# A change to a kernel

A Trainium2 kernel in raw Bass. Each change is traced through the code before it is run; then its result is given, and at the end why.

## The inputs

From the reference program:

~~~python
D_MODEL = 1024
BATCH = 1
SEQ = 256
DEPTH = 2
CONV_WIDTH = D_MODEL // 2
CONV_HEADS = 8
CONV_K = 3
POOL_WIDTH = D_MODEL // 2
POOL_WINDOWS = (2, 4, 8, 16)
POOL_GROUPS = len(POOL_WINDOWS)
POOL_GROUP_DIM = POOL_WIDTH // POOL_GROUPS
MIX_WIDTH = CONV_WIDTH + POOL_WIDTH
IN_COLS = 4 * CONV_WIDTH + 2 * POOL_WIDTH
NORM_EPS = 1e-6
N_MIXERS = 4
HEAD_DIM = 64
Q_BLOCK = 128
D_FF = 2816
EPS = 1e-6
NEG = -1e30
FORCE = 1e9
NSA_HQ = 16
NSA_HKV = 4
CMP_BLOCK = 32
CMP_STRIDE = 16
CMP_HIDDEN = 256
SEL_BLOCK = 64
SEL_TOPK = 16
NSA_WINDOW = 512
NSA_IN = NSA_HQ * HEAD_DIM + 6 * NSA_HKV * HEAD_DIM + 3 * NSA_HQ
DIFF_H = 8
DIFF_IN = 3 * DIFF_H * 2 * HEAD_DIM
GDN_H = 8
GDN_DK = 128
GDN_DV = 128
GDN_CONV = 4
GDN_CHUNK = 64
GDN_QKV = GDN_H * (2 * GDN_DK + GDN_DV)
GDN_IN = GDN_QKV + 2 * GDN_H + GDN_H * GDN_DV
SWA_HQ = 16
SWA_HKV = 4
SWA_WINDOW = 128
SWA_IN = (SWA_HQ + 2 * SWA_HKV) * HEAD_DIM
f32 = jnp.float32
_drawn_inputs = setup_inputs
def setup_inputs(seed=0):
    out = dict(first_inputs(seed))
    for name, value in second_inputs(seed + 1).items():
        if name != "x":
            out[name + "_2"] = value
    return out
def setup_inputs(seed=0):
    import zlib
    import numpy as np
    out = dict(_drawn_inputs(seed))
    spreads = {}
    factors = {'g_post': 2.785,
     'ffn1_norm_2': 5.364,
     'mix_norm_2': 3.338,
     'ffn2_norm_2': 6.351,
     'nsa_q_norm_2': 8.0,
     'nsa_k_norm_2': 8.0,
     'nsa_cmp_pos_2': 8.0,
     'diff_q_norm_2': 5.885,
     'diff_k_norm_2': 7.162,
     'diff_subln_2': 7.621}
    for name, (base, spread) in spreads.items():
        noise = np.random.default_rng([zlib.crc32(name.encode()), seed]).standard_normal(out[name].shape)
        drawn = base * np.exp(spread * noise) if base else spread * noise
        out[name] = __import__('jax').numpy.asarray(drawn.astype(out[name].dtype))
    for name, factor in factors.items():
        out[name] = (out[name] * factor).astype(out[name].dtype)
    return out
~~~

## The kernel

This version passes the check below. Parts that the changes do not touch are left out, as marked.

~~~python
import math
from contextlib import ExitStack
import concourse.bass as bass
from concourse import mybir
from concourse.alu_op_type import AluOpType as ALU
F32 = mybir.dt.float32
F32R = mybir.dt.float32r
I32 = mybir.dt.int32
ACT = mybir.ActivationFunctionType
AX = mybir.AxisListType
P = 128
T = 256
TT = T // P
D = 1024
# ... lines 15 to 22 left out
DH = 64
HQ = 16
HKV = 4
# ... lines 26 to 28 left out
NCMP = T // 16 - 1
NSA_IN = HQ * DH + 6 * HKV * DH + 3 * HQ
# ... lines 31 to 34 left out
SPL = 3
LEAD = SPL - 1
CH = 2048
CC = 256
# ... lines 39 to 44 stand in the diff
CONV_FFN = {0: 2, 1: 5, 2: 6, 3: 9}
CONV_NSA, CONV_NSA_O, CONV_DIFF, CONV_DIFF_O = 3, 4, 7, 8
OUT_BLK, OUT_NSA, OUT_DIFF = (0, 1), 3, 6
OUT_FFN = {0: 2, 1: 4, 2: 5, 3: 7}
class Tally:
    def __init__(self, sem):
        self.sem, self.n, self.it, self.per = sem, 0, None, 0
    def add(self, ins):
# ... lines 53 to 86 left out
def two_blocks_kernel(nc, a, out):
    ctx = ExitStack()
    with ctx:
        def sb(name, shape, dt=F32):
            return ctx.enter_context(nc.sbuf_tensor(name, shape, dt))
# ... lines 92 to 94 left out
        xn = sb("xn", [P, TT, D])
        proj = sb("proj", [P, 2 * 3072])
# ... lines 97 to 103 left out
        bias = sb("bias", [P, HQ, T])
        wpool = bias[:, 0:4, :].rearrange("p (l g) n -> p l (g n)", l=2).rearrange("p l (g n) -> p l g n", g=4)
        gate_row = bias[:, 4:8, :].rearrange("p h n -> p (h n)")
        bias_c = sb("bias_c", [P, TT, HQ, NCMP])
        dist = sb("dist", [P, T])
# ... lines 109 to 116 stand in the diff
        lam = sb("lam", [P, 4, DH])
# ... lines 118 to 127 left out
        stat = sb("stat", [P, 64])
        rs = sb("rs", [P, 64])
# ... lines 130 to 133 left out
        scratch = sb("scratch", [P, 2048])
# ... lines 135 to 140 stand in the diff
        z1 = pool_a
        v1 = scratch[:, 0:1024].rearrange("p (g t) -> p g t", t=T)
        silu_a = region[:, 4096:5120].rearrange("p (b n) -> p b n", b=2)
        sact = region[:, 5120:5632]
# ... lines 145 to 151 stand in the diff
        cmp_hi, cmp_lo = (v.rearrange("p k t -> p (k t)")[:, 0:1920]
# ... lines 153 to 158 left out
        kcn = cmp_small[0:HKV * NCMP, 0:2 * DH].rearrange("p (c d) -> p c d", c=2)
        kblk = cmp_small[:, 2 * DH:2 * DH + 2 * HKV * NCMP].rearrange("p (h m) -> p h m", h=HKV)
# ... lines 161 to 172 stand in the diff
        params_landed = sem("params_landed")
# ... lines 174 to 182 left out
        cols_ready = sem("cols_ready")
# ... lines 184 to 193 left out
        turned = sem("turned")
        feat_hi = sem("feat_hi")
        feat_ready = sem("feat_ready")
        proj_ready = sem("proj_ready")
# ... lines 198 to 203 left out
        dve_step = sem("dve_step")
# ... lines 205 to 207 left out
        cmpr_ready = sem("cmpr_ready")
# ... lines 209 to 221 left out
        qsq_ready = sem("qsq_ready")
        sq_free = sem("sq_free")
        qn_ready = sem("qn_ready")
        qk_turned = sem("qk_turned")
# ... lines 226 to 229 left out
        scored = sem("scored")
        probs = sem("probs")
        mixed = sem("mixed")
        probs_turned = sem("probs_turned")
        pT_act = sem("pT_act")
        pT_dve = sem("pT_dve")
        pv_ps = sem("pv_ps")
        combined = sem("combined")
# ... lines 238 to 240 left out
        w_at = {items[r][1:]: w for w, r in enumerate(w_raw)}
# ... lines 242 to 328 left out
            def step(ins):
                pool.wait_ge(pool_step, steps.add(ins))
# ... lines 331 to 395 left out
        att_steps = nsa_steps + diff_steps
        NA = len(att_steps)
        pj = proj[:, 0:TT * NSA_IN].rearrange("p (t n) -> p t n", t=TT)
        vblk = pj[0:8 * NCMP, :, 1024:1536]
        pd = proj[:, :].rearrange("p (t n) -> p t n", t=TT)
        pf = proj[:, :].rearrange("p (k t) -> p k t", t=T)
        twice = xn.rearrange("p t (b h c d) -> p t b h c d", b=2, h=HKV, c=2)
# ... lines 403 to 408 left out
        def nk(step):
            return NCMP if step[0] == "cmp" else P * (step[2] + 1)
        @block.scalar
        def _(act):
            steps = Tally(act_step)
            def step(ins):
                act.wait_ge(act_step, steps.value(steps.add(ins)))
# ... lines 416 to 423 left out
            def split_to(w):
                while split_at[0] <= min(w, NW - 1):
                    split_hi(split_at[0], n=size(items[w_raw[split_at[0]]]))
                    split_at[0] += 1
            def sumsq(n_x, n_ss):
                for tt in range(TT):
                    act.wait_ge(x_ready, 2 * n_x + tt + 1)
                    step(nc.scalar.activation(scratch[:, tt * D:(tt + 1) * D], x[:, tt, :], ACT.Square,
                                              accum_out=stat[:, tt:tt + 1]))
# ... lines 433 to 464 left out
            def evict(n, w, dst, func=ACT.Copy, width=None):
# ... lines 466 to 469 left out
                nc.scalar.activation(dst, src, func).then_inc(proj_ready, 1)
# ... lines 471 to 473 left out
            for l in range(2):
                if l == 0:
                    act.wait_ge(x_landed, 16)
                    for tt in range(TT):
                        step(nc.scalar.activation(scratch[:, tt * D:(tt + 1) * D], x[:, tt, :], ACT.Square,
                                                  accum_out=stat[:, tt:tt + 1]))
# ... lines 480 to 486 stand in the diff
                    w = w_at[("in1", l, c)]
                    split_to(w + LEAD)
# ... lines 489 to 495 left out
                for tt in range(TT):
# ... lines 497 to 500 left out
                    act.sem_inc(ss_ready, 1)
# ... lines 502 to 508 left out
            def turn_out(n, dst, gain, who):
# ... lines 510 to 531 stand in the diff
                            act.wait_ge(pv_ps, j - 1)
                        if s[0] == "cmp":
                            nc.scalar.activation(pT[0:8 * NCMP, j % 2, 0:T], acc[0:8 * NCMP, 4, 0:T], ACT.Copy)\
                              .then_inc(pT_act, 1)
# ... lines 536 to 547 stand in the diff
                        ins = nc.scalar.activation(
                            twice[:, tt, c - 4], acc[:, n % 4, tt * T:(tt + 1) * T].rearrange("p (h d) -> p h d", d=DH)
                            .unsqueeze(2).to_broadcast([P, HKV, 2, DH]), ACT.Copy)
                    ins.then_inc(proj_ready, 1)
# ... lines 552 to 563 left out
            split_to(w_at[("cmp", 0, 0)] + LEAD)
# ... lines 565 to 578 stand in the diff
            for kv in range(2):
                act.wait_ge(chunk_used, w_at[("cmp", kv, 1)] + 1)
                nc.scalar.activation(cmp_gt[:, kv, :], acc[0:HKV * NCMP, 4 + kv, 0:CMP_HIDDEN],
                                     ACT.Gelu_apprx_tanh).then_inc(gelu_ready, 1)
            def evict_heads(rnd, b):
                act.wait_ge(qk_turned, 4 * rnd + b + 1)
# ... lines 585 to 595 left out
            step(nc.scalar.activation(otmp[0:HKV * NCMP, 0:DH], acc[0:HKV * NCMP, 4, 0:DH], ACT.Square,
                                      accum_out=stat[0:HKV * NCMP, 4:5]))
            act.sem_inc(cmpk_sq, 1)
            act.wait_ge(cmpv_ps, 1)
            nc.scalar.activation(v60, acc[0:HKV * NCMP, 5, 0:DH], ACT.Copy).then_inc(cmp_sb, 1)
# ... lines 601 to 603 left out
            for e in range(2):
                half = slice(e * DH, (e + 1) * DH)
                nc.scalar.activation(kblk[half, :, e * NCMP:(e + 1) * NCMP],
                                     acc[half, 4, P:P + HKV * NCMP].rearrange("p (h n) -> p h n", h=HKV), ACT.Copy,
                                     scale=colB[half, B_NK:B_NK + 1]).then_inc(cmp_sb, 1)
# ... lines 609 to 615 left out
            to_features(CONV_DIFF, hT_hi, scale=lambda kt: colA[:, A_MIX + KD + kt:A_MIX + KD + kt + 1])
# ... lines 617 to 631 stand in the diff
                                     scale=gcol).then_inc(qk_act, 1)
            act.wait_ge(gexp_ready, 2)
            nc.scalar.activation(lam_s[:, 2:4], lam_s[:, 0:2], ACT.Exp).then_inc(gexp_ready, 1)
            attention(NS, NA)
            for tt in range(TT):
                act.wait_ge(combined, NA)
                nc.scalar.activation(scratch[:, tt * D:(tt + 1) * D], xn[:, tt, :], ACT.Square).then_inc(osq_ready, 1)
# ... lines 639 to 643 left out
        def _(dve):
            steps = Tally(dve_step)
            def step(ins):
                dve.wait_ge(dve_step, steps.value(steps.add(ins)))
# ... lines 648 to 673 left out
            def stream_to(w):
                end = w_raw[min(w, NW - 1)] + 1
                while raw_at[0] < end:
                    r = raw_at[0]
                    if items[r][0] == "ada":
                        accumulate_ada(r, items[r][1], items[r][2])
                    else:
                        split_lo(r, size(items[r]), w_raw.index(r))
                    raw_at[0] += 1
            def rsqrt(dst, src, n, inv_n, parts=P):
                m, u, v, h = (t[0:parts, 0:n] for t in (nt0, nt1, nt2, nt3))
                step(nc.vector.tensor_scalar(m, src, inv_n, EPS, ALU.mult, ALU.add))
                step(nc.vector.tensor_scalar(h, m, -0.5, None, ALU.mult))
                step(nc.vector.tensor_scalar(u.bitcast(I32), m.bitcast(I32), 1, None, ALU.logical_shift_right))
                step(nc.vector.tensor_scalar(v.bitcast(I32), u.bitcast(I32), -1.0, float(0x5F3759DF), ALU.mult,
                                             ALU.add))
                for i in range(3):
                    if n == 1:
                        step(nc.vector.scalar_tensor_tensor(out=u, in0=v, scalar=h, in1=v, op0=ALU.mult, op1=ALU.mult))
                    else:
                        step(nc.vector.tensor_tensor(u, v, v, ALU.mult))
                        step(nc.vector.tensor_tensor(u, u, h, ALU.mult))
                    step(nc.vector.scalar_tensor_tensor(out=dst if i == 2 else v, in0=u, scalar=1.5, in1=v,
                                                        op0=ALU.add, op1=ALU.mult))
            def normalise(n_ss, tiles=range(TT)):
                for tt in tiles:
                    dve.wait_ge(ss_ready, n_ss + tt + 1)
                    rsqrt(rs[:, tt:tt + 1], stat[:, tt:tt + 1], 1, 1.0 / D)
                    nc.vector.tensor_scalar(xn[:, tt, :], x[:, tt, :], rs[:, tt:tt + 1], None, ALU.mult)\
                      .then_inc(xn_ready, 1)
# ... lines 704 to 756 left out
            def ada_chunks(n):
                for _ in range(n):
                    accumulate_ada(raw_at[0], 0, items[raw_at[0]][2])
# ... lines 760 to 765 stand in the diff
            dve.sem_inc(colsd_ready, 1)
            nc.vector.memset(otmp[:, 0:1], 0.0).then_inc(gated, 1)
            def modulation(l, part):
                dve.wait_ge(mod_ps, 2 * l + part + 1)
                if part == 0:
# ... lines 771 to 775 left out
                    dve.sem_inc(diag_ready, 1)
                else:
# ... lines 778 to 785 left out
                    dve.sem_inc(diag_ready, 2)
            def pooling(l):
# ... lines 788 to 798 left out
                dve.sem_inc(pooled_ready, 1)
# ... lines 800 to 813 left out
            n_ss = 0
            x_updates = 0
# ... lines 816 to 828 stand in the diff
                for kt in range(KD):
# ... lines 830 to 833 left out
                for n, c in enumerate(IN1_ORDER):
# ... lines 835 to 848 left out
                    if n == 2:
                        dve.wait_ge(proj_ready, n_proj + 2)
                        pooling(l)
                    if n == 6:
                        dve.wait_ge(proj_ready, n_proj + 6)
                        conv(l)
                    if n == 8:
                        dve.wait_ge(proj_ready, n_proj + 8)
# ... lines 857 to 865 left out
                    if n == 10:
                        dve.wait_ge(proj_ready, n_proj + 10)
                        step(nc.vector.tensor_tensor(v1[:, :, :], v1[:, :, :], pf[:, 12:16, :], ALU.mult))
                for hf in range(2):
                    dve.wait_ge(proj_ready, n_proj + 11 + hf)
# ... lines 871 to 879 left out
                for tt in range(TT):
                    dve.wait_ge(ss_ready, n_ss + tt + 1)
# ... lines 882 to 885 left out
                    nc.vector.tensor_tensor(x[:, tt, :], x[:, tt, :], xn[:, tt, :], ALU.add).then_inc(x_ready, 1)
# ... lines 887 to 889 left out
            def ffn_all(q, n_ss):
                normalise(n_ss)
                g0 = gain_of[q]
# ... lines 893 to 908 stand in the diff
                                                         bias_c[:, s[2]], ALU.add))
                            step(nc.vector.tensor_reduce(out=nmax[:, b, :], in_=flat, axis=AX.X, op=ALU.max))
                            nc.vector.tensor_tensor(flat, flat, nmax[:, b, :].unsqueeze(2).to_broadcast([P, HQ, n]),
                                                    ALU.subtract).then_inc(scored, 1)
                        else:
# ... lines 914 to 928 left out
                            flat = sc[:, b, 0:4 * n].rearrange("p (m n) -> p m n", m=4)
                            nc.vector.tensor_reduce(out=nmax[:, b, 0:4], in_=flat, axis=AX.X, op=ALU.max,
                                                    negate=True).then_inc(scored, 1)
                    if first < i <= last:
                        j = i - 1
                        s = att_steps[j]
# ... lines 935 to 948 stand in the diff
                            for h in range(2):
                                step(nc.vector.tensor_scalar(pv[:, 2 + h, :], pv[:, 2 + h, :], ps[:, 2 + h:3 + h],
                                                             None, ALU.mult))
                                ins = nc.vector.scalar_tensor_tensor(out=pv[:, h, :], in0=pv[:, h, :],
                                                                     scalar=ps[:, h:h + 1], in1=pv[:, 2 + h, :],
                                                                     op0=ALU.mult, op1=ALU.add)
# ... lines 955 to 1010 stand in the diff
            n_ss += 2
            to_features(CONV_NSA, hT_hi_f, hT_lo, scale=lambda kt: colA[:, A_MIX + kt:A_MIX + kt + 1])
            for n, c in enumerate(NSA_ORDER):
                stream_to(w_at[("nsa", c)] + LEAD)
                if n == 4:
# ... lines 1016 to 1022 left out
                    for kv in range(2):
                        kv_v = kcT[:, kv].rearrange("p h (n m r) -> p m h n r", m=8, r=2)
                        for mh in range(2):
# ... lines 1026 to 1028 left out
                            step(nc.vector.tensor_tensor(
                                dst, src, pos.unsqueeze(2).unsqueeze(3).to_broadcast([P, 8, HKV, NCMP]), ALU.add))
# ... lines 1031 to 1060 stand in the diff
                dve.wait_ge(qk_turned, 4 * rnd + b + 1)
                dst = (qT if rnd == 0 else kT)[:, 2 * b:2 * b + 2, :]
# ... lines 1063 to 1077 left out
            for f in range(2):
                shape = [8 * NCMP, 8, DH]
                nc.vector.tensor_tensor(
                    vblk[:, f, :].rearrange("p (m d) -> p m d", d=DH),
                    acc[0:8 * NCMP, 7, f * DH:(f + 1) * DH].unsqueeze(1).to_broadcast(shape),
                    vmask[:, :].unsqueeze(2).to_broadcast(shape), ALU.mult).then_inc(vblk_ready, 1)
            dve.wait_ge(bias_ready, 1)
            attention(0, NS)
            for tt in range(TT):
                dve.sem_inc(xn_ready, 1)
# ... lines 1088 to 1096 left out
            n_ss += 2
# ... lines 1098 to 1116 stand in the diff
                                        ALU.mult).then_inc(qk_dve, 1)
# ... lines 1118 to 1121 left out
            for tt in range(TT):
                dve.wait_ge(osq_ready, tt + 1)
                step(nc.vector.tensor_reduce(out=stat[:, 8 * tt:8 * tt + 8],
                                             in_=scratch[:, tt * D:(tt + 1) * D].rearrange("p (g d) -> p g d", d=P),
                                             axis=AX.X, op=ALU.add))
            rsqrt(rs[:, 0:16], stat[:, 0:16], 16, 1.0 / P)
            for tt in range(TT):
                ov = xn[:, tt, :].rearrange("p (h d) -> p h d", d=P)
                ro = rs[:, 8 * tt:8 * tt + 8].unsqueeze(2).to_broadcast([P, DIFF_H, P])
                nc.vector.tensor_tensor(ov, ov, ro, ALU.mult).then_inc(xn_ready, 1)
# ... lines 1132 to 1137 left out
        def _(pe):
# ... lines 1139 to 1148 left out
            def cols_by_tokens(w, bank, it=0, first=None):
# ... lines 1150 to 1152 left out
                for ft in range(2):
                    o = acc[:, bank, ft * T:(ft + 1) * T]
                    cs = slice(ft * P, (ft + 1) * P)
                    for kt in range(KD):
                        if first is not None and ft == 0 and kt % 2 == 0:
                            pe.wait_ge(feat_ready, 8 * first + kt + 2)
# ... lines 1159 to 1162 left out
            def tokens_by_cols(w, bank, n=CC, first=None):
# ... lines 1164 to 1166 left out
                for tt in range(TT):
                    o = acc[:, bank, tt * T:tt * T + n]
                    ts = slice(tt * P, (tt + 1) * P)
                    for kt in range(KD):
                        if first is not None and tt == 0 and kt % 2 == 0:
                            pe.wait_ge(feat_ready, 8 * first + kt + 2)
# ... lines 1173 to 1193 left out
            pe.wait_ge(consts_ready, 2)
            pe.wait_ge(c_landed, 16)
            nc.tensor.transpose(acc[:, 7, 0:KD], rowsC[:, :], ident[0:KD, 0:KD]).then_inc(c_ps, 1)
            pe.wait_ge(params_landed, 16 * N_PARAMS)
            nc.tensor.transpose(acc[:, 0, 0:A_N], rowsA[0:A_N, :], ident[0:A_N, 0:A_N])
            nc.tensor.transpose(acc[:, 1, 0:B_N], rowsB[0:B_N, :], ident[0:B_N, 0:B_N]).then_inc(cols_ready, 1)
            def sum_modulation(l, part):
                pe.wait_ge(ada_ready, 2 * l + part)
                b = 0 if (l, part) == (1, 0) else 6
                for j in (range(0, 16) if part == 0 else range(16, 24)):
# ... lines 1204 to 1206 left out
            for r in range(8):
                pe.wait_ge(raw_done, r + 1)
# ... lines 1209 to 1215 stand in the diff
            for l in range(2):
                if l:
                    turn(l)
                for n, c in enumerate(IN1_ORDER):
                    w = w_at[("in1", l, c)]
                    chunk_ready(w)
                    if n >= 4:
                        pe.wait_ge(proj_ready, n_proj + n - 3)
# ... lines 1224 to 1278 left out
            def scores(i):
# ... lines 1280 to 1291 left out
                for m in range(4):
# ... lines 1293 to 1298 left out
                    else:
                        tt, h = s[2], 4 * s[1] + m
                        e, slot = m % 2, m // 2
                        br = 0 if s[0] == "sel" else 4
# ... lines 1303 to 1305 left out
                    ins = nc.tensor.matmul(o, q, k, start=True, stop=True)
# ... lines 1307 to 1313 stand in the diff
                        ins = nc.tensor.transpose(acc[0:8 * NCMP, 4, f * P:(f + 1) * P],
# ... lines 1315 to 1322 left out
                ins.then_inc(probs_turned, 1)
            def values(i):
                s = att_steps[i]
                b = i % 2
                O = acc[:, 6 + i % 2, :]
# ... lines 1328 to 1332 left out
                else:
                    blocks = s[2] + 1
                    diff = s[0] == "diff"
# ... lines 1336 to 1345 left out
                            ins = nc.tensor.matmul(o, pT[:, b, at:at + P], v, start=kt == 0, stop=kt == blocks - 1)
# ... lines 1347 to 1359 stand in the diff
                            n_mixed += 1
                            pe.wait_ge(mixed, n_mixed)
                        if j > first:
                            pe.wait_ge(pT_act, mapsA[j][0])
# ... lines 1364 to 1371 stand in the diff
                            pe.wait_ge(pT_dve, n_dve)
                        if att_steps[j][0] == "cmp":
                            pe.wait_ge(combined, j)
                        elif j >= first + 2:
                            pe.wait_ge(combined, j - 1)
# ... lines 1377 to 1380 left out
            for n, c in enumerate(NSA_ORDER):
                w = w_at[("nsa", c)]
                chunk_ready(w)
                if n >= 4:
                    pe.wait_ge(proj_ready, n_proj + n - 3)
                tokens_by_cols(w, n % 4, NGATE if c == 10 else CC, first=CONV_NSA if n == 0 else None)
                if n == 3:
                    for kv in range(2):
                        pe.wait_ge(proj_ready, n_proj + kv + 1)
# ... lines 1390 to 1398 left out
            pe.wait_ge(cmpr_ready, 2)
# ... lines 1400 to 1414 left out
            def turn_heads(src, bank, pair, tt):
                return nc.tensor.transpose(acc[:, bank, (pair % 2) * T + tt * P:(pair % 2) * T + tt * P + P], src,
                                           ident[:, :])
# ... lines 1418 to 1472 left out
            for n in range(12):
                w = w_at[("diff", n)]
                chunk_ready(w)
                if n >= 4:
                    pe.wait_ge(proj_ready, n_proj + n - 3)
# ... lines 1478 to 1489 stand in the diff
            turn(CONV_DIFF_O)
# ... lines 1491 to 1518 left out
~~~

## The check

Each version is built for the chip and then run in the instruction-level simulator with its race detector on. The run must end, and the outputs must be finite and agree with the reference within bounds. A version can fail by a data race, a semaphore race, a deadlock, NaN or inf, wrong values, a read of memory that it has not written, or a refusal by the build. The simulator fills memory that was never written with NaN and refuses most reads of bytes that still belong to an earlier tile.

## Change 1, to the kernel above

~~~diff
--- before.py
+++ after.py
@@ -39,6 +39,7 @@
 A_GPRE, A_GPOST, A_F1, A_MIX, A_F2, A_POOL, A_CONV, A_N = 0, 16, 32, 48, 64, 80, 88, 112
 B_BADA, B_POS, B_NQ, B_NK, B_DQ, B_DK, B_SUB, B_N = 0, 48, 80, 81, 84, 85, 86, 87
 IN1_ORDER = [8, 9, 0, 1, 4, 5, 10, 11, 6, 7, 2, 3]
+DIFF_BANKS = [4, 5, 6, 7, 0, 1, 2, 3]
 OUT1_ORDER = [2, 3, 0, 1]
 NSA_ORDER = [4, 5, 0, 1, 2, 3, 6, 8, 7, 9, 10]
 CONV_BLK = (0, 1)
@@ -109,8 +110,6 @@
         dist_c = sb("dist_c", [P, TT, NCMP])
         ident = sb("ident", [P, P])
         ones = sb("ones", [P, P])
-        rowsA = xn[:, 1, 0:P]
-        rowsB = xn[:, 1, P:2 * P]
         colA = sb("colA", [P, A_N])
         colB = sb("colB", [P, B_N])
         w2 = sb("w2", [P, 2, 2, DH])
@@ -135,6 +134,8 @@
         region = sb("region", [P, 7 * 1024])
         acc_ada = region[:, 0:3072]
         diag = xn[:, 0, :]
+        rowsA = region[:, 5120:5120 + P]
+        rowsB = region[:, 5120 + P:5120 + 2 * P]
         y1 = region[:, 3072:5120].rearrange("p (k t) -> p k t", t=T)
         pool_a = region[:, 5120:6144].rearrange("p (g t) -> p g t", t=T)
         pool_b = region[:, 6144:7168].rearrange("p (g t) -> p g t", t=T)
@@ -145,7 +146,7 @@
         h1 = region[:, 5120:7168].rearrange("p (k t) -> p k t", t=T)
         qT = region[:, 0:2048].rearrange("p (h t) -> p h t", t=T)
         kT = region[:, 2048:4096].rearrange("p (h t) -> p h t", t=T)
-        sc = region[:, 4096:6144].rearrange("p (b n) -> p b n", b=2)
+        sc = region[:, 4096:7168].rearrange("p (b n) -> p b n", b=3)
         pT = scratch.rearrange("p (b n) -> p b n", b=2)
         kcT = region[:, 0:2048].rearrange("p (k h t) -> p k h t", k=2, h=HKV)
         cmpR = scratch[:, 0:1920].rearrange("p (k m n) -> p k m n", k=2, m=CMP_TILES)
@@ -161,12 +162,13 @@
         sel = dist[0:HKV * NCMP, 0:240].rearrange("p (f m) -> p f m", f=2)
         vmask = sb("vmask", [8 * NCMP, 8])
         gates = sb("gates", [P, TT, NGATE])
-        nmax = sb("nmax", [P, 2, HQ])
+        nmax = sb("nmax", [P, 3, HQ])
         psums = sb("psums", [P, 4, HQ])
         rw = sb("rw", [P, HQ])
         ada2 = sb("ada2", [P, CC])
         rowsC = cmp_small[0:KD, 0:P]
         otmp = region[:, 6144:6656]
+        wtmp = proj[:, TT * NSA_IN:TT * NSA_IN + 512]
         whi_f, hT_hi_f, sT_hi_f, cmp_hi_f = (v.bitcast(F32) for v in (whi[:, :, :], hT_hi[:, :, :], sT_hi[:, :, :], cmp_hi))
         acc = ctx.enter_context(nc.psum_tensor("acc", [P, 8, 512], F32))
         raw_landed = [sem(f"raw_landed{i}") for i in range(RAW)]
@@ -480,7 +482,7 @@
                         act.sem_inc(ss_ready, 1)
                 else:
                     sumsq(1 - 1, None)
-                split_to(w_at[("in1", l, IN1_ORDER[0])] + LEAD - 1)
+                split_to(w_at[("in1", l, IN1_ORDER[0])] + (LEAD - 1 if l else 0))
                 act.wait_ge(diag_ready, 1 if l == 0 else 4)
                 to_features(l, hT_hi, scale=lambda kt: gain1[:, l, kt:kt + 1], shift=lambda kt: shift1[:, l, kt:kt + 1])
                 for n, c in enumerate(IN1_ORDER):
@@ -510,22 +512,9 @@
                 for b in range(n):
                     yield b
             def attention(first, last):
-                for i in range(first, last + 1):
-                    if i < last:
-                        s = att_steps[i]
-                        act.wait_ge(scored, i + 1)
-                        b = i % 2
-                        if s[0] == "cmp":
-                            nc.scalar.activation(sc[:, b, 0:HQ * NCMP], sc[:, b, 0:HQ * NCMP], ACT.Exp)\
-                              .then_inc(probs, 1)
-                        else:
-                            for m in range(4):
-                                v = sc[:, b, m * nk(s):(m + 1) * nk(s)]
-                                ins = nc.scalar.activation(v, v, ACT.Exp, bias=nmax[:, b, m:m + 1],
-                                                           accum_out=psums[:, i % 4, m:m + 1])
-                            ins.then_inc(probs, 1)
-                    if i > first:
-                        j = i - 1
+                for i in range(first, last + 2):
+                    if i >= first + 2:
+                        j = i - 2
                         s = att_steps[j]
                         act.wait_ge(probs_turned, j + 1)
                         if j >= first + 2:
@@ -536,12 +525,35 @@
                         else:
                             n = 4 * P if s[0] != "diff" else 2 * nk(s)
                             nc.scalar.activation(pT[:, j % 2, 0:n], acc[:, 4, 0:n], ACT.Copy).then_inc(pT_act, 1)
+                    if i < last:
+                        s = att_steps[i]
+                        act.wait_ge(scored, i + 1)
+                        b = i % 3
+                        if s[0] == "cmp":
+                            nc.scalar.activation(sc[:, b, 0:HQ * NCMP], sc[:, b, 0:HQ * NCMP], ACT.Exp)\
+                              .then_inc(probs, 1)
+                        else:
+                            for m in range(4):
+                                v = sc[:, b, m * nk(s):(m + 1) * nk(s)]
+                                ins = nc.scalar.activation(v, v, ACT.Exp, bias=nmax[:, b, m:m + 1],
+                                                           accum_out=psums[:, i % 4, m:m + 1])
+                            ins.then_inc(probs, 1)
             ffn_all(0)
             sumsq(2, None)
             to_features(CONV_NSA, hT_hi, scale=lambda kt: colA[:, A_MIX + kt:A_MIX + kt + 1])
             for n, c in enumerate(NSA_ORDER):
                 w = w_at[("nsa", c)]
                 split_to(w + LEAD)
+                if n in (8, 9):
+                    tt = n - 8
+                    act.wait_ge(proj_ready, 24 + 8)
+                    act.wait_ge(cmpr_ready, 2)
+                    if tt:
+                        act.wait_ge(sq_free, 1)
+                    nc.scalar.activation(scratch[:, 0:D], pj[:, tt, 0:D], ACT.Square).then_inc(qsq_ready, 1)
+                    ksw = pj[:, tt, 1536:2560].rearrange("p (b n) -> p b n", b=2)[:, :, 0:256]
+                    nc.scalar.activation(scratch[:, D:D + 512].rearrange("p (b n) -> p b n", b=2), ksw,
+                                         ACT.Square).then_inc(qsq_ready, 1)
                 if c in (4, 5):
                     act.wait_ge(chunk_used, w + 1)
                     for tt in range(TT):
@@ -565,14 +577,6 @@
             act.wait_ge(proj_ready, nc_proj)
             nc.scalar.activation(gates[:, :, :], pj[:, :, NSA_IN - NGATE:NSA_IN], ACT.Exp, scale=-1.0)\
               .then_inc(gexp_ready, 1)
-            act.wait_ge(cmpr_ready, 2)
-            for tt in range(TT):
-                if tt:
-                    act.wait_ge(sq_free, 1)
-                nc.scalar.activation(scratch[:, 0:D], pj[:, tt, 0:D], ACT.Square).then_inc(qsq_ready, 1)
-                ksw = pj[:, tt, 1536:2560].rearrange("p (b n) -> p b n", b=2)[:, :, 0:256]
-                nc.scalar.activation(scratch[:, D:D + 512].rearrange("p (b n) -> p b n", b=2), ksw,
-                                     ACT.Square).then_inc(qsq_ready, 1)
             for kv in range(2):
                 for half in range(2):
                     split_to(w_at[("cmp", kv, half)] + LEAD)
@@ -617,15 +621,15 @@
             for n in range(12):
                 w = w_at[("diff", n)]
                 split_to(w + LEAD)
+                if n in (8, 9):
+                    tt = n - 8
+                    act.wait_ge(proj_ready, 35 + 8)
+                    if tt:
+                        act.wait_ge(sq_free, 2 + tt)
+                    nc.scalar.activation(scratch[:, 0:2 * D], pd[:, tt, 0:2 * D], ACT.Square).then_inc(qsq_ready, 1)
                 evict(n, w, pd[:, :, n * CC:(n + 1) * CC], width=CC)
-            act.wait_ge(proj_ready, 35 + 8)
-            nq = 4
-            for tt in range(TT):
-                if tt:
-                    act.wait_ge(sq_free, 2 + tt)
-                nc.scalar.activation(scratch[:, 0:2 * D], pd[:, tt, 0:2 * D], ACT.Square).then_inc(qsq_ready, 1)
-            for b in (0, 2, 4, 6):
-                act.wait_ge(qk_turned, 8 + b + 1)
+            for b in (4, 6, 0, 2):
+                act.wait_ge(qk_turned, 8 + DIFF_BANKS.index(b) + 1)
                 dst = (qT if b < 4 else kT)[:, 2 * (b % 4):2 * (b % 4) + 2, :]
                 gcol = gq[:, 1:2] if b < 4 else colB[:, B_DK:B_DK + 1]
                 nc.scalar.activation(dst, acc[:, b, :].rearrange("p (h t) -> p h t", h=2), ACT.Copy,
@@ -760,6 +764,10 @@
                     raw_at[0] += 1
             dve.wait_ge(cact_ready, 1)
             ada_chunks(3)
+            normalise(0, [0])
+            ada_chunks(1)
+            normalise(0, [1])
+            ada_chunks(1)
             dve.wait_ge(cols_ready, 1)
             step(nc.vector.tensor_copy(colA[:, :], acc[:, 0, 0:A_N]))
             step(nc.vector.tensor_copy(colB[:, :], acc[:, 1, 0:B_N]))
@@ -816,13 +824,9 @@
             n_proj = 0
             for l in range(2):
                 if l == 0:
-                    ada_chunks(1)
-                    normalise(n_ss, [0])
-                    ada_chunks(2)
-                    normalise(n_ss, [1])
-                    ada_chunks(2)
+                    ada_chunks(3)
                     modulation(0, 0)
-                    stream_to(LEAD - 1)
+                    stream_to(0)
                 else:
                     normalise(n_ss)
                 n_ss += 2
@@ -893,16 +897,62 @@
                 to_features(CONV_FFN[q], hT_hi_f, hT_lo, scale=lambda kt: colA[:, g0 + kt:g0 + kt + 1])
                 ffn(q)
                 residual(OUT_FFN[q], 0.5)
+            def combine(j):
+                s = att_steps[j]
+                dve.wait_ge(pv_ps, j + 1)
+                O = acc[:, 6 + j % 2, :]
+                if s[0] == "diff":
+                    nc.vector.tensor_copy(xn[:, s[2], s[1] * 256:(s[1] + 1) * 256], O[:, 0:256])\
+                      .then_inc(combined, 1)
+                    return
+                if s[0] == "cmp":
+                    tt = s[2]
+                    step(nc.vector.reciprocal(rw[:, :], psums[:, j % 4, :]))
+                    step(nc.vector.tensor_tensor(
+                        rw[:, :], rw[:, :], gates[:, tt, :].rearrange("p (h b) -> p h b", b=3)[:, :, 0],
+                        ALU.mult))
+                    for half in range(2):
+                        tv = wtmp.rearrange("p (m d) -> p m d", d=DH)
+                        rb = rw[:, 8 * half:8 * half + 8].unsqueeze(2).to_broadcast([P, 8, DH])
+                        ov = xn[:, tt, half * 512:(half + 1) * 512]
+                        step(nc.vector.tensor_tensor(
+                            tv, acc[:, 6 + half, :].rearrange("p (m d) -> p m d", d=DH), rb, ALU.mult))
+                        ins = nc.vector.tensor_tensor(ov, ov, wtmp, ALU.add)
+                        if half == 0:
+                            step(ins)
+                    ins.then_inc(combined, 1)
+                    dve.wait_ge(combined, j + 1)
+                    return
+                br = {"sel": 1, "win": 2}[s[0]]
+                tt, nh, h0 = s[2], 4, 4 * s[1]
+                ps = psums[:, j % 4, 0:nh]
+                gv = gates[:, tt, 3 * h0:3 * (h0 + nh)].rearrange("p (h e b) -> p e h b", e=2, b=3)[:, :, :, br]
+                step(nc.vector.reciprocal(rw[:, 0:nh], ps))
+                rv = rw[:, 0:nh].rearrange("p (e h) -> p e h", e=2)
+                step(nc.vector.tensor_tensor(rv, rv, gv, ALU.mult))
+                Ov = O[:, 0:nh * DH].rearrange("p (m d) -> p m d", d=DH)
+                tv = wtmp[:, 0:nh * DH].rearrange("p (m d) -> p m d", d=DH)
+                ov = xn[:, tt, h0 * DH:(h0 + nh) * DH].rearrange("p (h e d) -> p e h d", e=2, d=DH)
+                rb = rw[:, 0:nh].unsqueeze(2).to_broadcast([P, nh, DH])
+                step(nc.vector.tensor_tensor(tv, Ov, rb, ALU.mult))
+                tv4 = wtmp[:, 0:nh * DH].rearrange("p (e h d) -> p e h d", e=2, d=DH)
+                if s[0] == "sel":
+                    nc.vector.tensor_copy(ov, tv4).then_inc(combined, 1)
+                else:
+                    nc.vector.tensor_tensor(ov, ov, tv4, ALU.add).then_inc(combined, 1)
+                dve.wait_ge(combined, j + 1)
             def attention(first, last):
-                for i in range(first, last + 2):
+                for i in range(first, last + 4):
+                    if i >= first + 4:
+                        combine(i - 4)
                     if i < last:
                         s = att_steps[i]
-                        b = i % 2
+                        b = i % 3
                         dve.wait_ge(qk_ps, i + 1)
-                        if i >= first + 2:
-                            dve.wait_ge(probs_turned, i - 1)
+                        if i >= first + 3:
+                            dve.wait_ge(probs_turned, i - 2)
                         n = nk(s)
-                        S = acc[:, 2 * b:2 * b + 2, :]
+                        S = acc[:, 2 * (i % 2):2 * (i % 2) + 2, :]
                         if s[0] == "cmp":
                             flat = sc[:, b, 0:HQ * n].rearrange("p (m n) -> p m n", m=HQ)
                             step(nc.vector.tensor_tensor(flat, S[:, 0, 0:HQ * n].rearrange("p (m n) -> p m n", m=HQ),
@@ -935,14 +985,14 @@
                         n = nk(s)
                         if s[0] == "cmp":
                             dve.wait_ge(probs, j + 1)
-                            flat = sc[:, j % 2, 0:HQ * n].rearrange("p (m n) -> p m n", m=HQ)
+                            flat = sc[:, j % 3, 0:HQ * n].rearrange("p (m n) -> p m n", m=HQ)
                             step(nc.vector.tensor_reduce(out=psums[:, j % 4, :], in_=flat, axis=AX.X, op=ALU.add))
                             nc.vector.tensor_tensor(flat, flat,
                                                     dist_c[:, s[2], :].unsqueeze(1).to_broadcast([P, HQ, n]),
                                                     ALU.mult).then_inc(mixed, 1)
                         elif s[0] == "diff":
                             dve.wait_ge(probs, j + 1)
-                            pv = sc[:, j % 2, 0:4 * n].rearrange("p (m n) -> p m n", m=4)
+                            pv = sc[:, j % 3, 0:4 * n].rearrange("p (m n) -> p m n", m=4)
                             ps = psums[:, j % 4, :]
                             step(nc.vector.reciprocal(ps[:, 0:4], ps[:, 0:4]))
                             step(nc.vector.tensor_scalar(ps[:, 2:4], ps[:, 2:4], lam_s[:, 5:6], None, ALU.mult))
@@ -955,56 +1005,13 @@
                                 if h == 0:
                                     step(ins)
                             ins.then_inc(mixed, 1)
+                    if first + 2 <= i < last + 2:
+                        j = i - 2
                         if mapsA[j][1] != (mapsA[j + 1][1] if j + 1 < NA else nd):
                             dve.wait_ge(probs_turned, j + 1)
                             if j >= first + 2:
                                 dve.wait_ge(pv_ps, j - 1)
                             nc.vector.tensor_copy(pT[:, j % 2, 512:1024], acc[:, 5, :]).then_inc(pT_dve, 1)
-                    if i >= first + 2:
-                        j = i - 2
-                        s = att_steps[j]
-                        dve.wait_ge(pv_ps, j + 1)
-                        O = acc[:, 6 + j % 2, :]
-                        if s[0] == "diff":
-                            nc.vector.tensor_copy(xn[:, s[2], s[1] * 256:(s[1] + 1) * 256], O[:, 0:256])\
-                              .then_inc(combined, 1)
-                            continue
-                        if s[0] == "cmp":
-                            tt = s[2]
-                            step(nc.vector.reciprocal(rw[:, :], psums[:, j % 4, :]))
-                            step(nc.vector.tensor_tensor(
-                                rw[:, :], rw[:, :], gates[:, tt, :].rearrange("p (h b) -> p h b", b=3)[:, :, 0],
-                                ALU.mult))
-                            for half in range(2):
-                                tv = otmp.rearrange("p (m d) -> p m d", d=DH)
-                                rb = rw[:, 8 * half:8 * half + 8].unsqueeze(2).to_broadcast([P, 8, DH])
-                                ov = xn[:, tt, half * 512:(half + 1) * 512]
-                                step(nc.vector.tensor_tensor(
-                                    tv, acc[:, 6 + half, :].rearrange("p (m d) -> p m d", d=DH), rb, ALU.mult))
-                                ins = nc.vector.tensor_tensor(ov, ov, otmp, ALU.add)
-                                if half == 0:
-                                    step(ins)
-                            ins.then_inc(combined, 1)
-                            dve.wait_ge(combined, j + 1)
-                            continue
-                        br = {"sel": 1, "win": 2}[s[0]]
-                        tt, nh, h0 = s[2], 4, 4 * s[1]
-                        ps = psums[:, j % 4, 0:nh]
-                        gv = gates[:, tt, 3 * h0:3 * (h0 + nh)].rearrange("p (h e b) -> p e h b", e=2, b=3)[:, :, :, br]
-                        step(nc.vector.reciprocal(rw[:, 0:nh], ps))
-                        rv = rw[:, 0:nh].rearrange("p (e h) -> p e h", e=2)
-                        step(nc.vector.tensor_tensor(rv, rv, gv, ALU.mult))
-                        Ov = O[:, 0:nh * DH].rearrange("p (m d) -> p m d", d=DH)
-                        tv = otmp[:, 0:nh * DH].rearrange("p (m d) -> p m d", d=DH)
-                        ov = xn[:, tt, h0 * DH:(h0 + nh) * DH].rearrange("p (h e d) -> p e h d", e=2, d=DH)
-                        rb = rw[:, 0:nh].unsqueeze(2).to_broadcast([P, nh, DH])
-                        step(nc.vector.tensor_tensor(tv, Ov, rb, ALU.mult))
-                        tv4 = otmp[:, 0:nh * DH].rearrange("p (e h d) -> p e h d", e=2, d=DH)
-                        if s[0] == "sel":
-                            nc.vector.tensor_copy(ov, tv4).then_inc(combined, 1)
-                        else:
-                            nc.vector.tensor_tensor(ov, ov, tv4, ALU.add).then_inc(combined, 1)
-                        dve.wait_ge(combined, j + 1)
             ffn_all(0, n_ss)
             n_ss += 2
             normalise(n_ss)
@@ -1031,30 +1038,33 @@
                         step(nc.vector.tensor_copy(cmp_hi[:, kv], cmpR[:, kv]))
                         nc.vector.tensor_tensor(cmp_lo[:, kv], cmpR[:, kv], cmp_hi_f[:, kv], ALU.subtract)\
                           .then_inc(cmpr_ready, 1)
+                if n in (8, 9):
+                    tt = n - 8
+                    dve.wait_ge(qsq_ready, 2 * tt + 2)
+                    step(nc.vector.tensor_reduce(out=stat[:, 8 + 24 * tt:32 + 24 * tt],
+                                                 in_=scratch[:, 0:24 * DH].rearrange("p (g d) -> p g d", d=DH),
+                                                 axis=AX.X, op=ALU.add))
+                    dve.sem_inc(sq_free, 1)
+                if n == 9:
+                    rsqrt(rs[:, 8:56], stat[:, 8:56], 48, 1.0 / DH)
+                if n == 10:
+                    for tt in range(TT):
+                        qv = pj[:, tt, 0:D].rearrange("p (h d) -> p h d", d=DH)
+                        rq = rs[:, 8 + 24 * tt:24 + 24 * tt].unsqueeze(2).to_broadcast([P, HQ, DH])
+                        nc.vector.tensor_tensor(qv, qv, rq, ALU.mult).then_inc(qn_ready, 1)
+                        for b in range(2):
+                            kv_ = pj[:, tt, 1536 + 512 * b:1792 + 512 * b].rearrange("p (h d) -> p h d", d=DH)
+                            rk = rs[:, 24 + 24 * tt + 4 * b:28 + 24 * tt + 4 * b]
+                            shape = [P, HKV, 2, DH]
+                            nc.vector.tensor_tensor(twice[:, tt, b], kv_.unsqueeze(2).to_broadcast(shape),
+                                                    rk.unsqueeze(2).unsqueeze(3).to_broadcast(shape),
+                                                    ALU.mult).then_inc(qn_ready, 1)
             stream_to(w_at[("cmp", 0, 0)] + LEAD)
             dve.wait_ge(gexp_ready, 1)
             step(nc.vector.tensor_scalar(gates[:, :, :], gates[:, :, :], 1.0, None, ALU.add))
             step(nc.vector.reciprocal(gates[:, :, :], gates[:, :, :]))
             dve.sem_inc(gexp_ready, 1)
-            for tt in range(TT):
-                dve.wait_ge(qsq_ready, 2 * tt + 2)
-                step(nc.vector.tensor_reduce(out=stat[:, 8 + 24 * tt:32 + 24 * tt],
-                                             in_=scratch[:, 0:24 * DH].rearrange("p (g d) -> p g d", d=DH),
-                                             axis=AX.X, op=ALU.add))
-                dve.sem_inc(sq_free, 1)
             stream_to(w_at[("cmp", 0, 1)] + LEAD)
-            rsqrt(rs[:, 8:56], stat[:, 8:56], 48, 1.0 / DH)
-            for tt in range(TT):
-                qv = pj[:, tt, 0:D].rearrange("p (h d) -> p h d", d=DH)
-                rq = rs[:, 8 + 24 * tt:24 + 24 * tt].unsqueeze(2).to_broadcast([P, HQ, DH])
-                nc.vector.tensor_tensor(qv, qv, rq, ALU.mult).then_inc(qn_ready, 1)
-                for b in range(2):
-                    kv_ = pj[:, tt, 1536 + 512 * b:1792 + 512 * b].rearrange("p (h d) -> p h d", d=DH)
-                    rk = rs[:, 24 + 24 * tt + 4 * b:28 + 24 * tt + 4 * b]
-                    shape = [P, HKV, 2, DH]
-                    nc.vector.tensor_tensor(twice[:, tt, b], kv_.unsqueeze(2).to_broadcast(shape),
-                                            rk.unsqueeze(2).unsqueeze(3).to_broadcast(shape),
-                                            ALU.mult).then_inc(qn_ready, 1)
             stream_to(w_at[("cmp", 1, 0)] + LEAD)
             stream_to(w_at[("cmp", 1, 1)] + LEAD)
             def evict_heads(rnd, b):
@@ -1098,19 +1108,22 @@
             to_features(CONV_DIFF, hT_hi_f, hT_lo, scale=lambda kt: colA[:, A_MIX + KD + kt:A_MIX + KD + kt + 1])
             for n in range(12):
                 stream_to(w_at[("diff", n)] + LEAD)
-            for tt in range(TT):
-                dve.wait_ge(qsq_ready, 4 + tt + 1)
-                step(nc.vector.tensor_reduce(out=stat[:, 32 * tt:32 * tt + 32],
-                                             in_=scratch[:, 0:2 * D].rearrange("p (g d) -> p g d", d=DH), axis=AX.X,
-                                             op=ALU.add))
-                dve.sem_inc(sq_free, 1)
-            rsqrt(rs[:, 0:64], stat[:, 0:64], 64, 1.0 / DH)
-            for tt in range(TT):
-                qv = pd[:, tt, 0:2 * D].rearrange("p (h d) -> p h d", d=DH)
-                rq = rs[:, 32 * tt:32 * tt + 32].unsqueeze(2).to_broadcast([P, 32, DH])
-                nc.vector.tensor_tensor(qv, qv, rq, ALU.mult).then_inc(qn_ready, 1)
-            for b in (1, 3, 5, 7):
-                dve.wait_ge(qk_turned, 8 + b + 1)
+                if n in (8, 9):
+                    tt = n - 8
+                    dve.wait_ge(qsq_ready, 4 + tt + 1)
+                    step(nc.vector.tensor_reduce(out=stat[:, 32 * tt:32 * tt + 32],
+                                                 in_=scratch[:, 0:2 * D].rearrange("p (g d) -> p g d", d=DH),
+                                                 axis=AX.X, op=ALU.add))
+                    dve.sem_inc(sq_free, 1)
+                if n == 9:
+                    rsqrt(rs[:, 0:64], stat[:, 0:64], 64, 1.0 / DH)
+                if n in (10, 11):
+                    tt = n - 10
+                    qv = pd[:, tt, 0:2 * D].rearrange("p (h d) -> p h d", d=DH)
+                    rq = rs[:, 32 * tt:32 * tt + 32].unsqueeze(2).to_broadcast([P, 32, DH])
+                    nc.vector.tensor_tensor(qv, qv, rq, ALU.mult).then_inc(qn_ready, 1)
+            for b in (5, 7, 1, 3):
+                dve.wait_ge(qk_turned, 8 + DIFF_BANKS.index(b) + 1)
                 dst = (qT if b < 4 else kT)[:, 2 * (b % 4):2 * (b % 4) + 2, :]
                 gcol = gq[:, 1:2] if b < 4 else colB[:, B_DK:B_DK + 1]
                 nc.vector.tensor_scalar(dst, acc[:, b, :].rearrange("p (h t) -> p h t", h=2), gcol, None,
@@ -1209,7 +1222,7 @@
                 for j in (2 * r, 2 * r + 1):
                     ins = nc.tensor.matmul(acc[:, 6, j:j + 1], acc_ada[:, j * P:(j + 1) * P], ones[:, 0:1],
                                            start=True, stop=True)
-                if r == 5:
+                if r == 4:
                     turn(0)
             ins.then_inc(mod_ps, 1)
             n_s = n_proj = 0
@@ -1307,7 +1320,7 @@
                 ins.then_inc(qk_ps, 1)
             def turn_probs(i):
                 s = att_steps[i]
-                b = i % 2
+                b = i % 3
                 n = nk(s)
                 if s[0] == "cmp":
                     for f in range(2):
@@ -1347,13 +1360,13 @@
                 ins.then_inc(pv_ps, 1)
             def attention(first, last):
                 n_mixed = 0 if first == 0 else 2
-                for i in range(first, last + 2):
+                for i in range(first, last + 3):
                     if i < last:
                         if i >= first + 2:
                             pe.wait_ge(scored, i - 1)
                         scores(i)
-                    if first < i <= last:
-                        j = i - 1
+                    if first + 2 <= i < last + 2:
+                        j = i - 2
                         s = att_steps[j]
                         pe.wait_ge(probs, j + 1)
                         if s[0] in ("cmp", "diff"):
@@ -1364,8 +1377,8 @@
                             if mapsA[j][1]:
                                 pe.wait_ge(pT_dve, mapsA[j][1])
                         turn_probs(j)
-                    if i >= first + 2:
-                        j = i - 2
+                    if i >= first + 3:
+                        j = i - 3
                         pe.wait_ge(pT_act, mapsA[j][0] + 1)
                         n_dve = mapsA[j + 1][1] if j + 1 < NA else nd
                         if n_dve:
@@ -1478,12 +1491,13 @@
                 tokens_by_cols(w, n % 4, first=CONV_DIFF if n == 0 else None)
             n_proj += 12
             pe.wait_ge(qn_ready, 8)
-            pe.wait_ge(proj_ready, n_proj)
-            for pair in range(16):
-                for tt in range(TT):
-                    ins = turn_heads(pd[:, tt, pair * P:(pair + 1) * P], pair // 2, pair, tt)
-                if pair % 2 == 1:
-                    ins.then_inc(qk_turned, 1)
+            for bank in DIFF_BANKS:
+                if bank < 4:
+                    pe.wait_ge(proj_ready, n_proj - 3 + bank)
+                for pair in (2 * bank, 2 * bank + 1):
+                    for tt in range(TT):
+                        ins = turn_heads(pd[:, tt, pair * P:(pair + 1) * P], bank, pair, tt)
+                ins.then_inc(qk_turned, 1)
             pe.wait_ge(qk_act, 8)
             pe.wait_ge(qk_dve, 8)
             attention(NS, NA)
~~~

### Trace

1. The diff in order.
- `DIFF_BANKS` is new. `rowsA`/`rowsB` move from `xn[:, 1, 0:256]` to `region[:, 5120:5376]`.
- `sc` grows to 3 slots (`region[:, 4096:7168]`), `nmax` to 3. `wtmp = proj[:, 5216:5728]` is new.
- ACT: first `split_to` bound for l = 0 falls to 0. In attention, the pT copy becomes j = i-2 and stands before exp. NSA squares move to n = 8, 9, diff squares to n = 8, 9. Diff evictions run in order 4, 6, 0, 2.
- DVE start: two `normalise(0, ...)` and two more `ada_chunks(1)` now precede `dve.wait_ge(cols_ready, 1)` and the copies of banks 0 and 1. Later chunks become 3, then `stream_to(0)`.
- DVE attention: `combine(i - 4)`, slot i%3, pT copy at i-2. NSA and diff norms move into the chunk loops.
- PE: `turn(0)` at r == 4 instead of 5. Attention turns j = i-2 and multiplies j = i-3. Diff head turns follow `DIFF_BANKS`.

2. Space. `TT * NSA_IN` = 2·(1024 + 1536 + 48) = 5216, so `wtmp` ends at 5728, inside 6144 columns. `sc` ends at 7168, exactly `region`'s width. `nmax` adds 64 bytes per partition. Slot use is at most 4·256 = 1024 columns for diff.

3. `rowsA`/`rowsB`. Why move them? `normalise(0, [1])` now writes `xn[:, 1, :]` before `cols_ready` is awaited, so they had to leave `xn`. `acc_ada` covers 0:3072 and does not reach 5120. The DMA loads are left out but use these names, and PE waits `params_landed` before transposing. This half is closed.

4. PSUM banks 0 and 1 at the start. PE writes `acc[:, 0, 0:A_N]` and `acc[:, 1, 0:B_N]`, increments `cols_ready`, then enters `for r in range(8)`. DVE reads both banks in `tensor_copy(colA...)` and `tensor_copy(colB...)`. Before the change, these steps completed before either tile was normalised, and `turn(0)` must wait for the normalised `xn`, so PE could not overwrite the banks first.

5. The new order by hand. DVE: chunks 0-2, tile 0 normalised (`xn_ready` 1), chunk 3, tile 1 (`xn_ready` 2), chunk 4, then `cols_ready`, then the copies. PE: at r = 4 it needs `raw_done` 5, which is supplied by chunk 4; matmuls j = 8, 9 go to bank 6; then `turn(0)`. Everything visible that it can need (5 chunks, 2 tiles) is signalled before the copies. The r loop has no wait on `colsd_ready`, the increment that follows the copies.

6. Which banks does `turn` write? Its body is left out. Eight feature tiles of 256 tokens fill 2048 columns, four banks if held at once. Bank 6 holds the modulation columns of r = 0-4, to be kept until `mod_ps`, so 4-7 is not usable. The first projection, into bank 0, waits `feat_ready` 8·first + kt + 2, starting at two tiles: this suits a layout with tiles 0 and 1 in bank 0. Banks 0-3 are the likely place; a cycle through 4 and 5 is not excluded. With 0-3, PE writes bank 0 while DVE's `colA` read is unordered with it, and likewise bank 1. The Trainium skill's PSUM page says a TensorE write and a VectorE read of the same bank and quadrant at once is a collision that the hardware does not arbitrate.

7. Does counting on DVE's side help? With 3 + 1 + 1 + 3 the chunks still total 8, so `raw_done` 6-8 follow the copies, but r == 4 needs only 5. With the old r == 5, PE would have needed `raw_done` 6, after the copies. Moving the turn to r = 4 removes that last ordering as well.

8. Weight splitting. `stream_to(0)` and `split_to(0)` both supply chunk 0, and `split_to(w + LEAD)` at n = 0 supplies 1 and 2. The counts agree.

9. Attention, middle trip i. PE `scores(i)` waits `scored` i-1, which frees S bank pair i%2. `turn_probs(i-2)` needs exp(i-2), mix(i-2) from DVE trip i-1, and pT copy i-3 from ACT trip i-1. `values(i-3)` needs copies made in ACT trip i-1 and DVE trip i-1. DVE trip i needs `pv_ps` i-3 (PE trip i-1) and `probs_turned` i-2 (turn i-3, PE trip i-1). DVE's own pT copy at i-2 needs turn i-2, which PE reaches in trip i without `scored` i+1. No cycle appears.

10. Slots and tail. `sc` slot i%3 last held i-3, freed by `probs_turned` i-2. `psums[i % 4]` was read by `combine(i-4)`, or by mix(i-4) where i-4 is a diff step, before `scored` i+1 lets a `sel`, `win` or diff exp(i) write it. pT slot j%2 waits `pv_ps` j-1. PE ends with values(last-1) at i = last+2, ACT copies last-1 at last+1, DVE combines last-1 at last+3. First trips are skipped by the bounds.

11. NSA squares. Eight evictions cover chunks 4, 5, 0, 1, 2, 3, 6, 8, so `proj_ready` 32 covers columns 0:1024, 1536:1792 and 2048:2304. `cmpr_ready` 2 frees `scratch`. DVE at n = 8 waits `qsq_ready` 2 and raises `sq_free`, which ACT at n = 9 needs. The scaling at n = 10 comes after both. Chunk 4/5 data in `twice` was consumed before `cmpR` was built at n = 4.

12. Diff. `proj_ready` 43 covers the eight q/k chunks. `qn_ready` reaches 8 after n = 11. Bank 0 was last used by n = 8, whose eviction is n_proj-3, and bank 3 waits n_proj; `DIFF_BANKS.index(b)` matches the order of `qk_turned` increments. `otmp` under `sc` slot 2 is no longer used in attention.

13. Ranking. The later pipeline and the moved norms hold on the printed lines. The exposed place is the start: the copies out of banks 0 and 1 now follow every signal that visibly admits `turn(0)`. The remaining doubt is the unseen bank choice or a wait in `turn`. A race on those banks is forecast as the first failure.

Verdict before the run: it fails with a data race (chance of passing: 36 in 100).

### Result

The version failed with a data race.

~~~text
PsumBankConflict: PSUM bank conflict (core 0): DVE READ(acc) and the earlier PE WRITE(acc) both use PSUM bank 0, partitions 0-31, and nothing orders them: the earlier instruction is PE instruction #23 and engine DVE is only synchronized with PE instructions through #3.
Prior Instruction I-4606 :  PE Matmult out=[dt.float32@acc_set+384:[[4096, 128], [1, 128]]] in=[dt.float32@ident_set:[[128, 128], [1, 128]], dt.float32@xn_set+1152:[[2048, 128], [1, 128]]] start_tensor_calc=True stop_tensor_calc=True is_transpose=True tile_size=(128, 128) tile_position=(0, 0)  update:S[turned]++1
Current Instruction I-2107 : DVE TensorCopy wait:S[cols_ready]>=1 out=[dt.float32@colA_set:[[112, 128], [1, 112]]] in=[dt.float32@acc_set:[[4096, 128], [1, 112]]]  update:S[dve_step]++1
~~~

## Trying a fix

Steps 4, 6 and 7 found this fault: DVE's `colA` copy, I-2107, reads bank 0 after PE #23, the transpose of `xn_set+1152` in `turn(0)`, wrote it, and DVE has followed PE only through #3. The copies must precede the signal that admits r == 4; placed before chunk 4, they cover bank 1 too.

~~~diff
--- before.py
+++ after.py
@@ -768,8 +768,8 @@
             ada_chunks(1)
             normalise(0, [1])
-            ada_chunks(1)
             dve.wait_ge(cols_ready, 1)
             step(nc.vector.tensor_copy(colA[:, :], acc[:, 0, 0:A_N]))
             step(nc.vector.tensor_copy(colB[:, :], acc[:, 1, 0:B_N]))
+            ada_chunks(1)
             dve.sem_inc(colsd_ready, 1)
             nc.vector.memset(otmp[:, 0:1], 0.0).then_inc(gated, 1)
~~~

PE's wait for `raw_done` 5 likely counts DVE's own chunk 4, which now follows both completed copies, so `turn(0)` cannot write bank 0 or 1 early. Both tiles remain normalised first, and eight chunks remain. `cols_ready` needs only the parameters and constants, so no cycle arises. What remains is a fault hidden later, in the longer attention pipeline or the moved norms; the trace found none there. Chance of passing: 77 in 100.

The patched version passed the check.

The run confirms that copying both parameter banks before the chunk that admits r == 4 clears the race, and no later fault shows; the patched version was not run on a chip. The patch cures the fault and keeps both early normalisations, the `if r == 4:` line and the pipelines. That DVE's chunk raises `raw_done` was a guess at left-out lines, marked likely. The increment of `cols_ready` also stands behind PE's wait for `c_landed`, which the try left out; that wait is for a load and adds no cycle. Given up is the fifth chunk's overlap with the wait for the parameters. Another place is PE: a wait for `colsd_ready` before `turn(0)`; it was not run.

## Why change 1 failed

The deciding rule is the exclusion by bank and quadrant, from the Trainium skill's PSUM page and the message: a TensorE write and a VectorE read of one bank and quadrant need an order between them. In the passing kernel DVE's program order, with the waits in `step`, gave it, since both normalisations and the sixth chunk came after the copies. On a chip the overlap is a `PSUM_COLLISION` with wrong reads, and a late copy would take turned activations as parameters. That harm follows from the page; it was not run.

The trace in hindsight. The forecast was right. Steps 4, 5 and 7 decided it: the copies now follow every visible signal that admits `turn(0)`. Step 6 left the banks open, since the body of `turn` is left out; the message settles bank 0. It does not name bank 1, though the same reasoning likely covers it. The counts of step 7 hold: 3 + 1 + 1 + 3 = 8 chunks, with r = 4 needing five. Steps 8 to 12 found no second fault, and the patched version passed with that code unchanged.

To carry over. When work is hoisted above a PSUM read on one engine, or a PE write is advanced, list each signal that admits the next PE write to that bank and check that one still comes after the read.
